# A change to a kernel

A Trainium2 kernel in Tile. Each change is traced through the code before it is run; then its result is given, and at the end why.

## The inputs

From the reference program:

~~~python
D_MODEL = 1024
BATCH = 1
SEQ = 512
DEPTH = 2
CHUNK = 64
N_A_LAYERS = DEPTH // 2
N_B_LAYERS = DEPTH - N_A_LAYERS
EPS = 1e-6
MA_HEADS = 8
MA_QK = 64
MA_V = D_MODEL // MA_HEADS
MA_CONV = 4
MA_QK_COLS = 2 * MA_HEADS * MA_QK
MA_PROJ = MA_QK_COLS + 2 * D_MODEL + 2 * MA_HEADS
SB_HEADS = 16
SB_DIM = D_MODEL // SB_HEADS
SB_BLOCK = 128
PEER_HEADS = 8
PEER_NKEYS = 128
PEER_EXPERTS = PEER_NKEYS * PEER_NKEYS
PEER_QDIM = 256
PEER_TOPK = 16
PEER_BLOCK = 128
kernel_name = 'hybrid_mlstm_stickbreaking_peer'
_drawn_inputs = setup_inputs
def setup_inputs(seed: int = 0) -> dict:
    key = jax.random.key(seed)
    ks = jax.random.split(key, 24)
    f32 = jnp.float32
    d = D_MODEL
    def nrm(k, shape, scale):
        return jax.random.normal(k, shape, f32) * scale
    def gain(k, shape):
        return 1.0 + 0.02 * jax.random.normal(k, shape, f32)
    if_base = jnp.concatenate([jnp.zeros((MA_HEADS,), f32), jnp.linspace(3.0, 6.0, MA_HEADS, dtype=f32)])
    return {
        'x': nrm(ks[0], (BATCH, SEQ, d), 1.0),
        'c': nrm(ks[1], (BATCH, d), 1.0),
        'ada_w': nrm(ks[2], (DEPTH, d, 6 * d), 0.5 * d ** -0.5),
        'ada_b': nrm(ks[3], (DEPTH, 6 * d), 0.01),
        'norm_mix_g': gain(ks[4], (DEPTH, d)),
        'norm_ffn_g': gain(ks[5], (DEPTH, d)),
        'ma_w_in': nrm(ks[6], (N_A_LAYERS, d, MA_PROJ), d ** -0.5),
        'ma_conv_w': nrm(ks[7], (N_A_LAYERS, MA_CONV, MA_QK_COLS), MA_CONV ** -0.5),
        'ma_b_if': if_base + nrm(ks[8], (N_A_LAYERS, 2 * MA_HEADS), 0.1),
        'ma_hnorm_g': gain(ks[9], (N_A_LAYERS, MA_HEADS, MA_V)),
        'ma_w_out': nrm(ks[10], (N_A_LAYERS, d, d), d ** -0.5),
        'kv_ada_w': nrm(ks[11], (d, 2 * d), 0.5 * d ** -0.5),
        'kv_ada_b': nrm(ks[12], (2 * d,), 0.01),
        'kv_norm_g': gain(ks[13], (d,)),
        'kv_w': nrm(ks[14], (d, 2 * d), d ** -0.5),
        'k_norm_g': gain(ks[15], (SB_DIM,)),
        'sb_w_q': nrm(ks[16], (N_B_LAYERS, d, d), d ** -0.5),
        'sb_q_norm_g': gain(ks[17], (N_B_LAYERS, SB_DIM)),
        'sb_w_out': nrm(ks[18], (N_B_LAYERS, d, d), d ** -0.5),
        'peer_w_q': nrm(ks[19], (DEPTH, d, PEER_HEADS * PEER_QDIM), d ** -0.5),
        'peer_sub_keys': nrm(ks[20], (DEPTH, 2, PEER_NKEYS, PEER_QDIM // 2), (PEER_QDIM // 2) ** -0.5),
        'peer_u': nrm(ks[21], (DEPTH, PEER_EXPERTS, d), d ** -0.5),
        'peer_v': nrm(ks[22], (DEPTH, PEER_EXPERTS, d), PEER_HEADS ** -0.5),
    }
def setup_inputs(seed=0):
    import zlib
    import numpy as np
    out = dict(_drawn_inputs(seed))
    spreads = {}
    factors = {'ada_b': 3.67,
     'norm_mix_g': 7.136,
     'norm_ffn_g': 4.581,
     'ma_hnorm_g': 8.0,
     'kv_ada_b': 8.0,
     'kv_norm_g': 8.0,
     'k_norm_g': 8.0,
     'sb_q_norm_g': 8.0}
    for name, (base, spread) in spreads.items():
        noise = np.random.default_rng([zlib.crc32(name.encode()), seed]).standard_normal(out[name].shape)
        drawn = base * np.exp(spread * noise) if base else spread * noise
        out[name] = __import__('jax').numpy.asarray(drawn.astype(out[name].dtype))
    for name, factor in factors.items():
        out[name] = (out[name] * factor).astype(out[name].dtype)
    return out
~~~

## The kernel

This version passes the check below. Parts that the changes do not touch are left out, as marked.

~~~python
from contextlib import ExitStack
import concourse.bass as bass
import concourse.tile as tile
from concourse import mybir
from concourse.masks import make_identity
F32 = mybir.dt.float32
F32R = mybir.dt.float32r
F16 = mybir.dt.float16
I32 = mybir.dt.int32
U32 = mybir.dt.uint32
AF = mybir.ActivationFunctionType
OP = mybir.AluOpType
AX = mybir.AxisListType
PSUM = bass.MemoryType.PSUM
DRAM = bass.MemoryType.DRAM
D = 1024
T = 512
KD = D // 128
EPS = 1e-6
NA = 128
LAYERS = 2
NGT = 1
ND = T - 128 * NGT
T0 = T - ND
NSUB = ND // 32
NGRP = NA // 4
GROW = NSUB * 128 + 32
NPRE = 68
RCHUNK = 2.0
KEEP = (4, 4)
DEPTH = 3
SHARE = (1, 3)
GSTEP = (6, 5, 4, 3, 2)
HLB = 3
CHUNK = 8
ROWS8 = ((0, 0), (0, 8), (1, 0), (2, 0))
NB4 = 13
NCAND = 8 * len(ROWS8) + 4 * NB4
GSCALE = 16384.0
MAGIC = 12582912.0
NEG = -3.0e38
TAP = None
def body(tc, nc, A, ctx):
    V, S, G, PE = nc.vector, nc.scalar, nc.gpsimd, nc.tensor
    const = ctx.enter_context(tc.tile_pool(name="const", bufs=1))
    xp = ctx.enter_context(tc.tile_pool(name="xp", bufs=1))
    wp = ctx.enter_context(tc.tile_pool(name="wp", bufs=3))
    dram = ctx.enter_context(tc.tile_pool(name="dram", bufs=1, space=DRAM))
    psA = ctx.enter_context(tc.tile_pool(name="psA", bufs=2, space=PSUM))
    def pp():
        return psA.tile([128, 512], F32, name="pp")
    cc = const.tile([128, KD], F32, name="cc")
    nc.sync.dma_start(cc, A["c"])
    csil = const.tile([128, KD], F32, name="csil")
    S.activation(csil, cc, AF.Silu)
    adab = const.tile([128, 14, KD], F32, name="adab")
    nc.sync.dma_start(adab[:, 0:12], A["ada_b"])
    nc.sync.dma_start(adab[:, 12:14], A["kv_ada_b"])
    mod = const.tile([128, 14, KD], F32, name="mod")
    gn = const.tile([128, 5, KD], F32, name="gn")
    nc.sync.dma_start(gn, A["gains"])
    geff = const.tile([128, 5, KD], F32, name="geff")
    ones = const.tile([128, 128], F32, name="ones")
    V.memset(ones, 1.0)
    eps = const.tile([128, 1], F32, name="eps")
    V.memset(eps, EPS)
    rt = const.tile([128, 4], F32, name="rt")
    scrap = const.tile([128, 1], F32, name="scrap")
    ident = const.tile([128, 128], F32, name="ident")
    make_identity(nc, ident)
    x = [xp.tile([128, T], F32, name=f"x{k}") for k in range(KD)]
    def hpair(pool):
        return [[pool.tile([128, T], F32R, name=f"h{a}{k}", bufs=1) for k in range(KD)] for a in "hl"]
    background = []
    def tick(n):
        for _ in range(min(n, len(background))):
            load, run = background.pop(0)
            load()
            if background:
                background[0][0]()
            run()
    def split(hi, lo, src, eng):
        S.copy(hi, src)
        eng.tensor_tensor(lo, src, hi.bitcast(F32), op=OP.subtract)
    def wload(ap, eng):
        raw = wp.tile([128, 1024], F32, name="wraw")
        nc.sync.dma_start(raw, ap)
        hi = wp.tile([128, 1024], F32R, name="whi", bufs=HLB)
        lo = wp.tile([128, 1024], F32R, name="wlo", bufs=HLB)
        split(hi, lo, raw, eng)
        return hi, lo
    def proj(ps, w, h, t0=0):
        (hi, lo), (hh, hl) = w, h
        n = 0
        for k in range(KD):
            ws = slice(k * 128, (k + 1) * 128)
            for a, b in ((hi, hh), (hi, hl), (lo, hh)):
                PE.matmul(ps, a[:, ws], b[k][:, t0:T], start=n == 0, stop=n == 3 * KD - 1)
                n += 1
    def proj_v(ap, vt, pool, h, ticks=0):
        hh, hl = h
        for half in range(2):
            pv = [pool.tile([128, 512], F32, name=f"pv{t}", bufs=1) for t in range(4)]
            for kk in range(4):
                hi, lo = wload(ap[half, kk], G)
                tick(ticks)
                for k2 in range(2):
                    k = 2 * kk + k2
                    ws = slice(k2 * 512, (k2 + 1) * 512)
                    for t in range(4):
                        ts = slice(t * 128, (t + 1) * 128)
                        for i, (a, b) in enumerate(((hh, hi), (hh, lo), (hl, hi))):
                            PE.matmul(pv[t], a[k][:, ts], b[:, ws], start=k == 0 and i == 0, stop=k == KD - 1 and i == 2)
            for t in range(4):
                S.copy(vt[t][:, half * 512:(half + 1) * 512], pv[t])
    def ada(j, ap, pool, ring=None, flush=False):
        def start():
            acc[j] = pool.tile([128, 1024], F32, name="acc", bufs=2)
        raw = {}
        def load(k):
            if k not in raw:
                raw[k] = ring[k % len(ring)] if ring else pool.tile([128, 1024], F32, name="araw", bufs=2)
                nc.sync.dma_start(raw[k], ap[k])
        def part(k):
            if k == 0:
                first = V.tensor_scalar(acc[j], raw[k], csil[:, 0:1], None, op0=OP.mult)
                if j in (2, 8):
                    tc.keep_in_program_order(first)
            else:
                V.scalar_tensor_tensor(acc[j], raw[k], csil[:, k:k + 1], acc[j], op0=OP.mult, op1=OP.add)
        def end():
            ps = pp()
            for k in range(KD):
                PE.matmul(ps[:, k:k + 1], acc[j][:, k * 128:(k + 1) * 128], ones[:, 0:1], start=True, stop=True)
            V.tensor_tensor(mod[:, j], ps[:, 0:KD], adab[:, j], op=OP.add)
            if j in scale_of:
                gain(scale_of[j], j)
        def step(k):
            def run():
                if k == 0:
                    start()
                part(k)
                if k == KD - 1:
                    ends.append(end)
                if ends and (k == 5 or k == KD - 1 and flush):
                    ends.pop(0)()
            return lambda: load(k), run
        return [step(k) for k in range(KD)]
    acc, sums, ends = {}, {}, []
    scale_of = {1: 0, 4: 1, 7: 2, 10: 3, 13: 4}
    def gain(i, j):
        V.scalar_tensor_tensor(geff[:, i], mod[:, j], 1.0, gn[:, i], op0=OP.add, op1=OP.mult)
    def square(ss, k, pool, eng=None):
        if k == 0 and eng:
            sums[0] = pool.tile([128, T], F32, name="sqs", bufs=1)
            S.activation(sums[0], x[k], AF.Square)
            return
        sq = pool.tile([128, T], F32, name="sq", bufs=2)
        S.activation(sq, x[k], AF.Square)
        if eng and k < KD - 2:
            eng.tensor_tensor(sums[0], sums[0], sq, op=OP.add)
            return
        for a in ([sums[0]] if eng and k == KD - 2 else []) + [sq]:
            for t in range(4):
                PE.matmul(ss[:, t:t + 1], a[:, t * 128:(t + 1) * 128], ones[:, 0:1],
                          start=t == 0 and a is (sums[0] if eng else sq) and k == (KD - 2 if eng else 0),
                          stop=k == KD - 1 and t == 3)
    def sqrt_ahead():
        tc.keep_in_program_order(S.activation(scrap, eps, AF.Sqrt))
    def rstd(ss, pin=False):
        S.activation(rt, ss[:, 0:4], AF.Sqrt, bias=eps, scale=1.0 / D)
        r = V.reciprocal(rt, rt)
        if pin:
            tc.keep_in_program_order(r)
    def across(pool):
        pr = pp()
        for t in range(4):
            PE.matmul(pr[:, t * 128:(t + 1) * 128], rt[:, t:t + 1].to_broadcast([128, 128]), ident, start=True, stop=True)
        rr = pool.tile([128, T], F32, name="rr", bufs=1)
        V.tensor_copy(rr, pr)
        return rr
    def in_order():
        return tc.manual_schedule(engines={nc.vector.engine, nc.scalar.engine, nc.gpsimd.engine})
    def scaled(i, k, xa):
        tc.keep_in_program_order(S.activation(xa[k], x[k], AF.Copy, scale=geff[:, i, k:k + 1]))
    def modulate(h, rr, i, xa, j, pool):
        for k in range(KD):
            u = pool.tile([128, T], F32, name="u", bufs=2)
            if k % 2:
                G.tensor_tensor(u, xa[k], rr, op=OP.mult)
            else:
                V.scalar_tensor_tensor(u, x[k], geff[:, i, k:k + 1], rr, op0=OP.mult, op1=OP.mult)
            sh = mod[:, j, k:k + 1]
            S.activation(h[0][k], u, AF.Identity, bias=sh)
            V.scalar_tensor_tensor(h[1][k], u, sh, h[0][k].bitcast(F32), op0=OP.add, op1=OP.subtract)
    def ada_of(l, j, pool, ring=None, flush=False):
        return ada(l * 6 + j, A["ada_w"][l, j], pool, ring, flush)
    def residual(e, ps, j):
        V.scalar_tensor_tensor(x[e], ps, mod[:, j, e:e + 1], x[e], op0=OP.mult, op1=OP.add)
    def out_proj(ap, j, h, pool, ticks=0):
        with tc.tile_pool(name="ss", bufs=1, space=PSUM) as sp:
            ss = sp.tile([128, 512], F32, name="ss")
            for e in range(KD):
                w = wload(ap[e], G)
                tick(ticks)
                ps = pp()
                proj(ps, w, h)
                residual(e, ps, j)
                square(ss, e, pool, G)
                if e == KD - 3:
                    sqrt_ahead()
            rstd(ss)
    def mlstm():
        with ExitStack() as st:
            keep = st.enter_context(tc.tile_pool(name="ml", bufs=1))
            s1 = st.enter_context(ExitStack())
            hin = s1.enter_context(tc.tile_pool(name="mlh", bufs=1))
            qk = [keep.tile([128, T], F32, name=f"qk{e}") for e in range(8)]
            vt = [keep.tile([128, D], F32, name=f"vt{t}") for t in range(4)]
            hx = hpair(hin)
            ahead = []
            with tc.tile_pool(name="nrm", bufs=1) as nrm:
                ss = pp()
                for k in range(KD):
                    square(ss, k, nrm)
                ms = ExitStack()
                ms.enter_context(tc.manual_schedule(engines={nc.tensor.engine, nc.vector.engine, nc.sync.engine}))
                for f in ada_of(0, 1, keep, vt):
                    f[0]()
                    f[1]()
                rstd(ss)
                rr = across(nrm)
                for k in range(KD):
                    G.tensor_tensor(qk[k], x[k], rr, op=OP.mult)
                steps = ada_of(0, 0, keep, vt, True)
                for f in steps[:6]:
                    f[0]()
                    f[1]()
                for k in range(KD):
                    S.activation(qk[k], qk[k], AF.Copy, scale=geff[:, 0, k:k + 1])
                for f in steps[6:]:
                    f[0]()
                    f[1]()
                ahead += [wload(A["w_gate"], G), wload(A["w_qk"][0], G), wload(A["w_qk"][1], G)]
                for k in range(KD):
                    sh = mod[:, 0, k:k + 1]
                    S.activation(hx[0][k], qk[k], AF.Identity, bias=sh)
                    V.scalar_tensor_tensor(hx[1][k], qk[k], sh, hx[0][k].bitcast(F32), op0=OP.add, op1=OP.subtract)
                ms.close()
            for j in range(2, 6):
                background.extend(ada_of(0, j, keep, flush=j == 5))
            for j in range(2):
                background.extend(ada_of(1, j, keep))
            for j in range(2):
                background.extend(ada(12 + j, A["kv_ada_w"][j], keep, flush=j == 1))
            oc = keep.tile([128, 64], F32, name="oc")
            V.memset(oc, 0.0)
            V.memset(oc[:, 32:33], 1.0)
            cw = keep.tile([128, 8, 4], F32, name="cw")
            nc.sync.dma_start(cw, A["conv"])
            hg = keep.tile([128, 8], F32, name="hg")
            nc.sync.dma_start(hg, A["hnorm"])
            bif = keep.tile([8, 2], F32, name="bif")
            nc.sync.dma_start(bif, A["b_if"])
            sel = keep.tile([8, 8, 128], F32, name="sel")
            for h in range(8):
                V.tensor_copy(sel[:, h], ident[0:8, h:h + 1].to_broadcast([8, 128]))
            early = ExitStack()
            row = early.enter_context(tc.tile_pool(name="mlrow", bufs=1))
            wk = early.enter_context(tc.tile_pool(name="mlc", bufs=2))
            if True:
                w = ahead.pop(0)
                ps = pp()
                proj(ps, w, hx)
                gi = row.tile([8, T], F32, name="gi")
                gf = row.tile([8, T], F32, name="gf")
                S.copy(gi, ps[0:8])
                S.copy(gf, ps[32:40])
                V.tensor_scalar(gi, gi, bif[:, 0:1], None, op0=OP.add)
                V.tensor_scalar(gf, gf, bif[:, 1:2], None, op0=OP.add)
                lf = row.tile([8, T], F32, name="lf")
                S.activation(lf, gf, AF.Abs)
                S.activation(lf, lf, AF.Exp, scale=-1.0)
                S.activation(lf, lf, AF.Ln, bias=ones[0:8, 0:1])
                V.scalar_tensor_tensor(lf, gf, 0.0, lf, op0=OP.min, op1=OP.subtract)
                mt = row.tile([8, T], F32, name="mt")
                V.tensor_tensor_scan(mt, lf, gi, 0.0, OP.add, OP.max)
                bb = row.tile([8, T], F32, name="bb")
                for I in range(4):
                    s = slice(I * 128, (I + 1) * 128)
                    V.tensor_tensor_scan(bb[:, s], lf[:, s], lf[:, s], 0.0, OP.add, OP.bypass)
                em = lf
                S.activation(em, mt, AF.Exp, scale=-1.0)
                rw = keep.tile([8, T], F32, name="rw")
                V.tensor_tensor(rw, bb, mt, op=OP.subtract)
                pairs = [(I, J) for I in range(4) for J in range(I, 4)]
                cb = row.tile([8, 10, 128], F32, name="cb")
                for n, (I, J) in enumerate(pairs):
                    if I == J:
                        s = slice(I * 128, (I + 1) * 128)
                        V.tensor_tensor(cb[:, n], gi[:, s], bb[:, s], op=OP.subtract)
                    else:
                        V.tensor_scalar(cb[:, n], cb[:, n - 1], bb[:, J * 128 - 1:J * 128], None, op0=OP.add)
            for e in range(8):
                w = ahead.pop(0) if ahead else wload(A["w_qk"][e], G)
                tick(2 if e else 0)
                ps = pp()
                proj(ps, w, hx)
                buf = wk.tile([128, T + 3], F32, name="cbuf")
                V.memset(buf[:, 0:3], 0.0)
                S.copy(buf[:, 3:T + 3], ps)
                cv = wk.tile([128, T], F32, name="cv")
                V.tensor_scalar(cv, buf[:, 3:T + 3], cw[:, e, 3:4], None, op0=OP.mult)
                for i in range(3):
                    V.scalar_tensor_tensor(cv, buf[:, i:T + i], cw[:, e, i:i + 1], cv, op0=OP.mult, op1=OP.add)
                S.activation(qk[e], cv, AF.Silu)
            pc = pp()
            for n in range(10):
                PE.transpose(pc[:, n * 8:(n + 1) * 8], cb[:, n], ident[0:8, 0:8])
            for J in range(4):
                PE.transpose(pc[:, 80 + J * 8:88 + J * 8], em[:, J * 128:(J + 1) * 128], ident[0:8, 0:8])
            cols = keep.tile([128, 14, 8], F32, name="cols")
            V.tensor_copy(cols.rearrange("p a b -> p (a b)"), pc[:, 0:112])
            early.close()
            wk = s1.enter_context(tc.tile_pool(name="mlw", bufs=2))
            with tc.tile_pool(name="mlpv", bufs=1, space=PSUM) as pvp:
                proj_v(A["w_v"], vt, pvp, hx, 2)
            og = [wk.tile([128, T], F32, name=f"og{e}", bufs=1) for e in range(8)]
            num = [keep.tile([128, T], F32, name=f"num{e}") for e in range(8)]
            def gate_steps():
                for e in range(8):
                    hi, lo = wload(A["w_o"][e], G)
                    ps = pp()
                    n = 0
                    for k in range(KD):
                        ws = slice(k * 128, (k + 1) * 128)
                        for a, b in ((hi, hx[0]), (hi, hx[1]), (lo, hx[0])):
                            PE.matmul(ps, a[:, ws], b[k], start=n == 0, stop=n == 3 * KD - 1)
                            n += 1
                            if n == 3 * KD:
                                S.copy(og[e], ps)
                            yield
            gates = gate_steps()
            def gate(n):
                for _ in range(n):
                    next(gates, None)
            with tc.tile_pool(name="mlps", bufs=1, space=PSUM) as pq:
                dn = pq.tile([64, T], F32, name="dn")
                def totals(h, *srcs):
                    for i, src in enumerate(srcs):
                        PE.matmul(dn[32 * i:32 * i + 32], oc[:, 32 - h:64 - h], src, start=h == 0, stop=h == 7)
                def rows_of(h):
                    rb = pq.tile([128, T], F32, name="rb", bufs=2)
                    PE.matmul(rb, sel[:, h], rw, start=True, stop=True)
                    return rb
                def scores_of(h, I):
                    e, r0 = h // 2, 64 * (h % 2)
                    rows = slice(r0, r0 + 64)
                    sp = pq.tile([128, T], F32, name="sp", bufs=2)
                    PE.matmul(sp[:, I * 128:T], qk[4 + e][rows, I * 128:I * 128 + 128], qk[e][rows, I * 128:T],
                              start=True, stop=True)
                    return sp
                def weights_of(h, I, rb, sp):
                    lo, s = I * 128, slice(I * 128, T)
                    Dm = wk.tile([128, T], F32, name="Dm")
                    for J in range(I, 4):
                        js = slice(J * 128, (J + 1) * 128)
                        n = pairs.index((I, J))
                        if I == J:
                            V.tensor_scalar(Dm[:, js], rb[:, js], cols[:, n, h:h + 1], 0.0, op0=OP.add, op1=OP.min)
                            S.activation(Dm[:, js], Dm[:, js], AF.Exp)
                        else:
                            S.activation(Dm[:, js], rb[:, js], AF.Exp, bias=cols[:, n, h:h + 1])
                    G.affine_select(Dm[:, lo:lo + 128], Dm[:, lo:lo + 128], pattern=[[1, 128]], compare_op=OP.is_ge,
                                    fill=0.0, base=0, channel_multiplier=-1)
                    Pm = wk.tile([128, T], F32, name=f"P{min(I, 1)}")
# ... lines 377 to 382 left out
                for h in range(8):
                    pn = pq.tile([128, T], F32, name="pn")
                    sps = [scores_of(h, 0), scores_of(h, 1)]
                    P0 = None
                    for I in range(4):
                        Pm = weights_of(h, I, rb, sps[I])
                        tick(1)
                        gate(GSTEP[I])
                        if I == 0 and late:
                            totals(h - 1, *late)
                        s = slice(I * 128, T)
# ... lines 394 to 396 left out
                        if I == 0:
                            P0 = Pm
                        else:
                            G.tensor_tensor(P0[:, s], P0[:, s], Pm[:, s], op=OP.add)
                    if h < 7:
# ... lines 402 to 404 left out
                    sq = wk.tile([128, T], F32, name="cv")
# ... lines 406 to 411 left out
                rows2 = keep.tile([8, 2, T], F32, name="rows2")
# ... lines 413 to 418 left out
                dm = keep.tile([128, 4, 8], F32, name="dm")
# ... lines 420 to 430 left out
            keep2 = st.enter_context(tc.tile_pool(name="ml2", bufs=1))
            wk = st.enter_context(tc.tile_pool(name="mlw2", bufs=2))
            hout = hpair(keep2)
            with tc.tile_pool(name="mlps2", bufs=2, space=PSUM) as pq:
                for h in range(8):
                    rb = pq.tile([128, T], F32, name="rb")
# ... lines 437 to 439 left out
                    y = wk.tile([128, T], F32, name="cv")
                    V.tensor_tensor(y, num[h], rb, op=OP.mult)
                    split(hout[0][h], hout[1][h], y, (V, G)[h % 2])
            tick(len(background))
            while ends:
                ends.pop(0)()
            out_proj(A["w_out"], 2, hout, wk)
    def stick():
        with ExitStack() as st:
            keep = st.enter_context(tc.tile_pool(name="sb", bufs=1))
            s1 = st.enter_context(ExitStack())
            hin = s1.enter_context(tc.tile_pool(name="sbh", bufs=1))
            wk = s1.enter_context(tc.tile_pool(name="sbw", bufs=2))
            hx = hpair(hin)
            hq = hpair(s1.enter_context(tc.tile_pool(name="sbq", bufs=1)))
            nrm = s1.enter_context(tc.tile_pool(name="sbn", bufs=1))
            kT = [keep.tile([128, T], F32, name=f"kT{e}") for e in range(8)]
            qT = [keep.tile([128, T], F32, name=f"qT{e}") for e in range(8)]
            for j in (2, 4, 3, 5):
                background.extend(ada_of(1, j, wk, flush=j == 5))
            g2 = keep.tile([128, 2], F32, name="g2")
            nc.sync.dma_start(g2, A["qk_gain"])
            V.tensor_scalar(g2[:, 1:2], g2[:, 1:2], 0.125, None, op0=OP.mult)
            oc = keep.tile([128, 2, 32], F32, name="oc2")
# ... lines 464 to 472 left out
            vt = [keep.tile([128, D], F32, name=f"sv{t}") for t in range(4)]
            nq = keep.tile([128, 4, 16], F32, name="nq")
            rq = keep.tile([128, 4, 16], F32, name="rq")
            with tc.tile_pool(name="sbps", bufs=1, space=PSUM) as pq:
                def head_sums(e, src, sqs, ss):
                    sq = wk.tile([128, T], F32, name="sq2", bufs=4)
                    S.activation(sq, src, AF.Square)
                    sqs.append(sq)
                    if e % 4 == 3:
                        for i in range(4):
                            PE.matmul(ss[32 * i:32 * i + 32], oc[:, e // 4], sqs.pop(0), start=e == 3, stop=e == 7)
                def head_rms(ss, dst):
                    rows = wk.tile([128, T], F32, name="sq2", bufs=4)
                    V.tensor_copy(rows, ss)
                    tp = pp()
                    for J in range(4):
                        PE.transpose(tp[:, J * 128:(J + 1) * 128], rows[:, J * 128:(J + 1) * 128], ident)
                    for g in range(2):
                        S.activation(dst[:, :, 8 * g:8 * g + 8].rearrange("p J (j r) -> p J j r", r=2),
                                     tp.rearrange("p (J j r) -> p J j r", J=4, j=4)[:, :, :, 2 * g:2 * g + 2],
                                     AF.Sqrt, bias=eps, scale=1.0 / 64.0)
                ssk = pq.tile([128, T], F32, name="ssk")
                ssq = pq.tile([128, T], F32, name="ssq")
                sqs = []
                for e in range(8):
                    w = wload(A["w_k"][e], G)
                    tick(2 if e else 0)
                    ps = pp()
                    proj(ps, w, hx)
# ... lines 502 to 514 left out
                rk = keep.tile([128, 4, 16], F32, name="rk")
# ... lines 516 to 520 left out
                for e in range(8):
                    ps = pp()
                    rx = wk.tile([128, 4, 2, 64], F32, name="rx", bufs=1)
# ... lines 524 to 528 left out
                proj_v(A["kv_v"], vt, pq, hx, 1)
            tick(len(background))
            s1.close()
            wk = st.enter_context(tc.tile_pool(name="sbw2", bufs=2))
            oh, ol = hpair(wk)
            with tc.tile_pool(name="sbps2", bufs=1, space=PSUM) as pq:
                def scores(h):
# ... lines 536 to 538 left out
                    for J in range(4):
                        n = (J + 1) * 128
                        js = slice(J * 128, n)
                        z = pq.tile([128, T], F32, name="z", bufs=3)
                        PE.matmul(z[:, :n], qT[e][rows, js], kT[e][rows, :n], start=True, stop=True)
                        p = wk.tile([128, n], F32, name=f"p{J}")
                        m = wk.tile([128, T], F32, name="m", bufs=3)
# ... lines 546 to 551 left out
                        ex = wk.tile([128, T + 1], F32, name="ex", bufs=3)
# ... lines 553 to 558 left out
                def turn(h, ps, aT):
                    b = h % 2
                    for J in range(4):
                        tp = pq.tile([128, 4, 128], F32, name="tp", bufs=2)
                        for I in range(J + 1):
                            PE.transpose(tp[:, I], ps[J][:, I * 128:(I + 1) * 128], ident)
                        if b:
                            dst = aT[:, J + 1, 0:J + 1]
                        else:
                            dst = aT[:, 0:J + 1, J]
                        if J == 3:
                            S.copy(dst, tp[:, 0:J + 1])
                        else:
                            V.tensor_copy(dst, tp[:, 0:J + 1])
                def mix(e, aT):
                    po = pq.tile([128, T], F32, name="po")
                    for I in range(4):
                        s = slice(I * 128, T)
                        for b in range(2):
                            a = aT[:, I + 1:5, I] if b else aT[:, I, I:4]
                            c = slice(64 * b, 64 * b + 64)
                            PE.matmul(po[c, s], vt[I][:, e * 128 + 64 * b:e * 128 + 64 * b + 64], a,
                                      start=I == 0, stop=I == 3)
                    S.copy(oh[e], po)
                    V.tensor_tensor(ol[e], po, oh[e].bitcast(F32), op=OP.subtract)
                ps = scores(0)
                aT = None
                for h in range(16):
                    nx = scores(h + 1) if h < 15 else None
                    if h % 2 == 0:
                        aT = wk.tile([128, 5, 4, 128], F32, name="aT")
# ... lines 590 to 594 left out
    iota = const.tile([128, 128], F16, name="iota")
    G.iota(iota, pattern=[[1, 128]], base=0, channel_multiplier=0, allow_small_or_imprecise_dtypes=True)
    def bc(a, *dims):
        return a.to_broadcast([128, *dims])
    def top16(m, ix, s):
        V.max(m[:, 0:8], s)
        V.max_index(ix[:, 0:8], m[:, 0:8], s)
        V.match_replace(s, m[:, 0:8], s, NEG)
        V.max(m[:, 8:16], s)
        V.max_index(ix[:, 8:16], m[:, 8:16], s)
    def route(t, tv, ti, sc, gdst, out):
        cd = sc.tile([128, 8, NCAND], F32, name="cd")
# ... lines 607 to 613 left out
        gt = sc.tile([128, 8, 16], F32, name="gt")
        px = sc.tile([128, 8, 16], U32, name="px")
# ... lines 616 to 618 left out
        eg = sc.tile([128, 8, 16], F32, name="eg")
# ... lines 620 to 623 left out
        def small(name, dt=F32):
            return sc.tile([128, 128], dt, name=name)
        def floor(dst, src, step):
            V.tensor_scalar(dst, src, 1.0 / step, -0.5 + 0.5 / step, op0=OP.mult, op1=OP.add)
            V.tensor_scalar(dst, dst, MAGIC, None, op0=OP.add)
            V.tensor_scalar(dst, dst, MAGIC, None, op0=OP.subtract)
# ... lines 630 to 662 left out
        t16 = sc.tile([128, 16, 16], F16, name="t16")
# ... lines 664 to 666 left out
        for n, src in enumerate((ii, jj)):
            pd = sc.tile([128, 128, 2], F16, name="pd")
            V.tensor_copy(pd, bc(src[:, :, None], 128, 2))
            yield 0.2
            eq = sc.tile([128, 128, 16], F16, name="eq", bufs=1)
# ... lines 672 to 686 left out
        sm = sc.tile([128, 8], F32, name="sm")
# ... lines 688 to 694 left out
    def peer(l):
        U, Vw, Ur, Vr = A["u"][l], A["v"][l], A["u_rows"][l], A["v"][l].rearrange("a p d -> (a p) d")
        Gd = dram.tile([NGRP, 128, GROW], F32, name=f"g{l}")
        keep = KEEP[l]
        with ExitStack() as st:
            kp = st.enter_context(tc.tile_pool(name="pk", bufs=1))
            ap = st.enter_context(tc.tile_pool(name="pact", bufs=3))
            htok = kp.tile([128, D], F32, name="htok")
            pidx = kp.tile([128, 128], I32, name="pidx")
            pg = kp.tile([128, 128], F32, name="pg")
            held = [kp.tile([128, 4, ND], F32, name=f"sp{g}") for g in range(keep)]
            spd = {g: dram.tile([128, 4 * ND], F32, name=f"spd{l}_{g}") for g in range(keep, NPRE // 4)}
            h = hpair(kp)
            identr = kp.tile([128, 128], F32R, name="identr")
            V.tensor_copy(identr, ident)
            with tc.tile_pool(name="pnrm", bufs=1) as nrm:
                xa = [nrm.tile([128, T], F32, name=f"xa{k}") for k in range(KD)]
# ... lines 712 to 716 left out
            with ExitStack() as s1:
                lst = s1.enter_context(tc.tile_pool(name="plst", bufs=1))
                tv = [lst.tile([128, 16, 16], F32, name=f"tv{t}") for t in range(4)]
                ti = [lst.tile([128, 16, 16], U32, name=f"ti{t}") for t in range(4)]
                with tc.tile_pool(name="pq", bufs=2) as sc, tc.tile_pool(name="pqs", bufs=1, space=PSUM) as pq:
                    keys = sc.tile([128, 2, 128], F32, name="keys", bufs=1)
                    nc.sync.dma_start(keys, A["keys"][l])
                    for e in range(16):
# ... lines 725 to 727 left out
                        qf = sc.tile([128, T], F32, name="qf")
                        S.copy(qf, ps)
                        sp = pq.tile([128, 4, 128], F32, name="sp", bufs=2)
                        for t in range(4):
                            PE.matmul(sp[:, t], qf[:, t * 128:(t + 1) * 128], keys[:, e % 2], start=True, stop=True)
                        sf = sc.tile([128, 4, 128], F32, name="sf", bufs=4)
# ... lines 734 to 736 left out
                pq = s1.enter_context(tc.tile_pool(name="pps", bufs=1, space=PSUM))
                sc = s1.enter_context(tc.tile_pool(name="psc", bufs=1))
                gp = s1.enter_context(tc.tile_pool(name="pg", bufs=2))
                i4 = bc(iota.rearrange("p (a b) -> p a b", b=2)[:, None], CHUNK, 64, 2)
                def pairs(o):
                    return o.rearrange("p t (a b) -> p t a b", b=2)
                parts, nxt = [], [0]
                def fetch():
                    if nxt[0] == NPRE:
                        return
                    raw = wp.tile([128, 1024], F32, name="wraw")
                    nc.sync.dma_start(raw, U[nxt[0]])
                    hi = wp.tile([128, 1024], F32R, name="whi", bufs=HLB)
                    S.copy(hi, raw)
                    parts.append([raw, hi, None])
                    nxt[0] += 1
                def remainder():
                    for p in parts[:1]:
                        if p[2] is None:
                            p[2] = wp.tile([128, 1024], F32R, name="wlo", bufs=HLB)
                            V.tensor_tensor(p[2], p[0], p[1].bitcast(F32), op=OP.subtract)
                def early_acts():
                    for a in range(NPRE):
                        _, hi, lo = parts.pop(0)
                        fetch()
                        ps = pq.tile([128, ND], F32, name="ua", bufs=3, padded_shape=[128, 512])
                        n = 0
                        for k in range(KD):
                            ws = slice(k * 128, (k + 1) * 128)
                            for p, q in ((hi, h[0]), (hi, h[1]), (lo, h[0])):
# ... lines 767 to 770 left out
                                if n == 3 * KD:
                                    if a // 4 < keep:
                                        S.activation(held[a // 4][:, a % 4], ps, AF.Gelu)
                                    else:
                                        ga = ap.tile([128, ND], F32, name="ga")
# ... lines 776 to 779 left out
                def run(n):
                    for _ in range(n):
                        next(acts, None)
                s1.enter_context(tc.manual_schedule(engines={nc.tensor.engine, nc.vector.engine, nc.scalar.engine}))
                def routed(t):
                    gg = sc.tile([128, 128], F32, name="gg")
                    keys = []
                    yield from route(t, tv[t], ti[t], sc, gg, keys)
                    tp = pq.tile([128, 3, 128], F32, name="tp")
                    for i, s in enumerate((*keys, gg)):
                        PE.transpose(tp[:, i], s, ident)
                    aT, bT = (lst.tile([128, 128, 2], F16, name=n, bufs=2) for n in ("aT", "bT"))
                    g16 = lst.tile([128, 128], F16, name="g16")
                    gs, gh, gl = (lst.tile([128, 128], F32, name=n, bufs=2) for n in ("gs", "gh", "gl"))
                    g2 = lst.tile([128, 128, 2], F16, name="g2", bufs=2)
# ... lines 795 to 805 left out
                def gathered():
                    keys = []
                    yield from route(0, tv[0], ti[0], sc, pg, keys)
                    V.scalar_tensor_tensor(pidx, keys[0], 128.0, keys[1], op0=OP.mult, op1=OP.add)
                    yield 0.2
                def advance(gen, us):
                    while us > 0:
                        d = next(gen, None)
                        if d is None:
                            return False
                        us -= d
                    return True
                heads, ahead = {}, [0]
                fetch()
                fetch()
# ... lines 821 to 829 left out
                while advance(gen, 3.0):
                    run(24)
                    ahead[0] += 1
                def expand(t, o):
                    aT, bT, gh, gl, g2 = heads[t]
                    def dup(s):
                        return bc(s[:, o:o + CHUNK][:, :, None, :], CHUNK, 64, 2)
                    oB = gp.tile([128, CHUNK, 128], F16, name="oB", bufs=3)
                    oA = gp.tile([128, CHUNK, 128], F16, name="oA", bufs=2)
                    oH = gp.tile([128, CHUNK, 128], F16, name="oH", bufs=2)
                    oL = gp.tile([128, CHUNK, 128], F16, name="oL", bufs=2)
# ... lines 841 to 849 left out
                def scale(oB, oA, oH, oL, gl, o):
                    for n in range(*SHARE):
                        S.activation(oL[:, n], oA[:, n], AF.Copy, scale=gl[:, o + n:o + n + 1])
                def place(s, c, stg, oB, oA, oH, oL, gl, o):
                    for j in range(CHUNK // 4):
                        gps = pq.tile([128, 4, 128], F32, name="gps", bufs=2)
                        for i in range(4):
                            n = 4 * j + i
                            PE.matmul(gps[:, i], oB[:, n], oH[:, n], start=True, stop=False)
                            PE.matmul(gps[:, i], oB[:, n], oL[:, n], start=False, stop=True)
                        k = c * CHUNK + 4 * j
                        S.activation(stg[:, :, k:k + 4], gps.rearrange("p t a -> p a t"), AF.Copy, scale=1.0 / GSCALE)
                    if c == 32 // CHUNK - 1:
                        nc.scalar.dma_start(Gd[:, :, s * 128:(s + 1) * 128].rearrange("g p c -> p g c"),
                                            stg.rearrange("p (g a) t -> p g (a t)", a=4))
                late = None
                chunks, sofar, ran = (4 - NGT) * 128 // CHUNK, 0, 0
                rest = 24 * (NPRE - ahead[0]) - 12
                def share():
                    n = rest * sofar // (2 * chunks) - ran
                    run(n)
                    return n
                for t in range(NGT, 4):
                    gen = routed(t + 1) if t < 3 else gathered()
                    for sub in range(4):
                        stg = gp.tile([128, 128, 32], F32, name="stg")
# ... lines 876 to 889 left out
            with ExitStack() as s1:
                yq = s1.enter_context(tc.tile_pool(name="py", bufs=1, space=PSUM))
                vp = s1.enter_context(tc.tile_pool(name="pv", bufs=2))
                nt = ND // 128
                y = [[yq.tile([128, 512], F32, name=f"y{t}_{d}") for d in range(2)] for t in range(nt)]
                pre, post = list(range(NPRE // 4)), list(range(NPRE // 4, NGRP))
                order = []
                for n, g in enumerate(post):
                    order.append(g)
                    while pre and len(pre) > (NPRE // 4) * (1 - (n + 1) / len(post)):
                        order.append(pre.pop(0))
                order += pre
                uw = vp.tile([128, 128], F32, name="uw", bufs=1)
                yt = vp.tile([128, D], F32, name="yt", bufs=1)
                def gather(rows, n):
                    r = vp.tile([128, D], F32, name="rows", bufs=4)
                    tc.keep_in_program_order(G.indirect_dma_start(
                        out=r, out_offset=None, in_=rows,
                        in_offset=bass.IndirectOffsetOnAxis(ap=pidx[:, n:n + 1], axis=0)))
                    return r
                def gather_u(n):
                    r = gather(Ur, n)
                    V.scalar_tensor_tensor(r, r, 1.0, htok, op0=OP.mult, op1=OP.mult, accum_out=uw[:, n:n + 1])
                def gather_w():
                    S.activation(uw, uw, AF.Gelu)
                    V.tensor_tensor(uw, uw, pg, op=OP.mult)
                def gather_v(n):
                    r = gather(Vr, n)
                    if n == 0:
                        V.tensor_scalar(yt, r, uw[:, 0:1], None, op0=OP.mult)
                    else:
                        V.scalar_tensor_tensor(yt, r, uw[:, n:n + 1], yt, op0=OP.mult, op1=OP.add)
                todo = [(gather_u, n) for n in range(128)] + [(gather_w,)] + [(gather_v, n) for n in range(128)]
                total, spread, step = len(todo), NA - NPRE - 1 - DEPTH, 0
                def act(a, ga):
                    hi, lo = wload(U[a], V)
                    ps = pp()
                    n = 0
                    for k in range(KD):
                        ws = slice(k * 128, (k + 1) * 128)
                        for p, q in ((hi, h[0]), (hi, h[1]), (lo, h[0])):
                            PE.matmul(ps[:, :ND], p[:, ws], q[k][:, T0:T], start=n == 0, stop=n == 3 * KD - 1)
                            n += 1
                    S.activation(ga, ps[:, :ND], AF.Gelu)
                flat = [4 * g + i for g in order for i in range(4)]
                gbs, gas = {}, {}
                def gload(g):
                    gbs[g] = vp.tile([128, NSUB, 4, 32], F32, name="gb")
                    nc.sync.dma_start(gbs[g].rearrange("p s a t -> p (s a t)"), Gd[g, :, 0:NSUB * 128])
                    if g < keep:
                        gas[g] = held[g]
                    elif g < NPRE // 4:
                        gas[g] = vp.tile([128, 4, ND], F32, name="ga4")
                        nc.sync.dma_start(gas[g].rearrange("p a n -> p (a n)"), spd[g])
                def weights(a):
# ... lines 945 to 948 left out
                    else:
                        ga = ap.tile([128, ND], F32, name="ga")
                        act(a, ga)
                    W = vp.tile([128, ND], F32, name="W", bufs=2)
                    V.tensor_tensor(W.rearrange("p (s t) -> p s t", t=32), ga.rearrange("p (s t) -> p s t", t=32),
                                    gbs[a // 4][:, :, a % 4], op=OP.mult)
                    Wh = vp.tile([128, ND], F32R, name="Wh", bufs=DEPTH + 1)
                    Wl = vp.tile([128, ND], F32R, name="Wl", bufs=DEPTH + 1)
# ... lines 957 to 959 left out
                for n, a in enumerate(flat):
                    vh, vl = wload(Vw[a], V)
                    Wh, Wl = ready.pop(0)
                    if n + DEPTH < NA:
                        ready.append(weights(flat[n + DEPTH]))
                        step += flat[n + DEPTH] >= NPRE
                    while todo and len(todo) > total * (1 - step / spread):
                        f, *args = todo.pop(0)
                        f(*args)
                    for t in range(nt):
                        ts = slice(t * 128, (t + 1) * 128)
                        for i, (wa, vb) in enumerate(((Wh, vh), (Wh, vl), (Wl, vh))):
                            for d in range(2):
                                PE.matmul(y[t][d], wa[:, ts], vb[:, d * 512:(d + 1) * 512], start=n == 0 and i == 0,
                                          stop=n == NA - 1 and i == 2)
                for f, *args in todo:
                    f(*args)
# ... lines 977 to 980 left out
                for t in range(nt):
                    o = vp.tile([128, D], F32, name="rows", bufs=4)
# ... lines 983 to 986 left out
                for k in range(KD):
# ... lines 988 to 991 left out
                    if l + 1 < LAYERS:
                        sqs.append(vp.tile([128, T], F32, name=f"sq{k}", bufs=1))
# ... lines 994 to 996 left out
                if l + 1 < LAYERS:
                    for k in (5, 6):
                        V.tensor_tensor(sqs[4], sqs[4], sqs[k], op=OP.add)
                    for i, k in enumerate((0, 4, 7)):
                        for t in range(4):
                            PE.matmul(y[0][0][:, t:t + 1], sqs[k][:, t * 128:(t + 1) * 128], ones[:, 0:1],
                                      start=i == 0 and t == 0, stop=i == 2 and t == 3)
                    rstd(y[0][0])
    for k in range(KD):
# ... lines 1006 to 1015 left out
def layout(inputs):
    import numpy as np
    I = {k: np.asarray(v) for k, v in inputs.items()}
    def cc(a):
        return np.ascontiguousarray(a)
    def wt(w):
        return cc(w.reshape(8, 128, w.shape[1] // 128, 128).transpose(2, 1, 0, 3).reshape(-1, 128, 1024))
    def wv(w):
        return cc(w.reshape(4, 2, 128, 2, 512).transpose(3, 0, 2, 1, 4).reshape(2, 4, 128, 1024))
    def col(g):
        return cc(g.reshape(-1, 8, 128).transpose(2, 0, 1))
# ... lines 1027 to 1061 left out
def build(nc, arrays):
    A = {n: nc.dram_tensor("in_" + n, a.shape, mybir.dt.from_np(a.dtype), kind="ExternalInput").ap()
         for n, a in arrays.items()}
    A["out"] = nc.dram_tensor("out_x", (128, 8, 512), F32, kind="ExternalOutput").ap()
    for n in ("u", "u_rows", "v"):
        A[n] = [A[f"{n}{l}"] for l in range(LAYERS)]
    with tile.TileContext(nc, schedule_with_timeline_sim=True) as tc:
        with ExitStack() as ctx:
            body(tc, nc, A, ctx)
def kernel(**inputs):
    import numpy as np
    import concourse.bacc as bacc
    from concourse.bass_utils import run_bass_kernel_spmd as run
    arrays = layout(inputs)
    nc = bacc.Bacc("TRN2", target_bir_lowering=False, num_devices=1)
    build(nc, arrays)
    r = run(nc, [{"in_" + n: a for n, a in arrays.items()}], core_ids=[0])
    o = r.results[0]["out_x"]
    return np.ascontiguousarray(o.transpose(1, 0, 2).reshape(1024, 512).T)[None]
~~~

## The check

Each version is built for the chip and then run in the instruction-level simulator with its race detector on. The run must end, and the outputs must be finite and agree with the reference within bounds. A version can fail by a data race, a semaphore race, a deadlock, NaN or inf, wrong values, a read of memory that it has not written, or a refusal by the build. The simulator fills memory that was never written with NaN and refuses most reads of bytes that still belong to an earlier tile. Tile gives a tile its slot at its first write; tiles of one tag take their slots in the order in which the code first writes them, while other ready work may be reordered; a deadlock over slots is found when the kernel is built. The race detector takes semaphore waits and drains, with what follows from them, as order. Queue order serves between TensorE's matmuls and transposes, except in the row-tile case below; on another engine it does not order a compute instruction's write after an earlier compute instruction's read, whatever the distance. It also counts as data races, when nothing orders them, two engines on one PSUM bank and 32-partition quadrant, reads included; two matmuls from different row tiles of one tiling mode into one bank and quadrant; and two Pool instructions in which different Q7 cores both read or both write the same 16 partitions, the cores being counted from each operand's start partition. A wait on an engine's compute instruction covers its earlier compute instructions. Most reads of SBUF or PSUM bytes last written under another tensor's name are refused, padding included.

## Change 1, to the kernel above

~~~diff
--- before.py
+++ after.py
@@ -76,8 +76,8 @@
         for _ in range(min(n, len(background))):
             load, run = background.pop(0)
             load()
-            if background:
-                background[0][0]()
+            for ahead, _ in background[:2]:
+                ahead()
             run()
     def split(hi, lo, src, eng):
         S.copy(hi, src)
@@ -119,7 +119,7 @@
         raw = {}
         def load(k):
             if k not in raw:
-                raw[k] = ring[k % len(ring)] if ring else pool.tile([128, 1024], F32, name="araw", bufs=2)
+                raw[k] = ring[k % len(ring)] if ring else pool.tile([128, 1024], F32, name="araw", bufs=3)
                 nc.sync.dma_start(raw[k], ap[k])
         def part(k):
             if k == 0:
@@ -142,7 +142,7 @@
                 part(k)
                 if k == KD - 1:
                     ends.append(end)
-                if ends and (k == 5 or k == KD - 1 and flush):
+                if ends and (k == 6 or k == KD - 1 and flush):
                     ends.pop(0)()
             return lambda: load(k), run
         return [step(k) for k in range(KD)]
~~~

### Trace

1. The diff, hunk by hunk.
- Hunk 1, `tick`: the lookahead calls the load of the next two background steps instead of one. It touches tag `araw` and the `nc.sync` DMA queue.
- Hunk 2, `load`: `araw` ([128, 1024] F32) goes from `bufs=2` to `bufs=3`, in pools `keep` (mlstm) and `wk` (stick). The `ring` branch is unchanged.
- Hunk 3, `step`: a pending `end` is popped at `k == 6` instead of `k == 5`. It touches `acc` (`bufs=2`), PSUM tag `pp`, `mod`, `geff`.

2. Does the name `ahead` in `tick` clobber the list `ahead` of `mlstm`? It is assigned inside `tick`, so it is local there. `_` is rebound by the inner loop, but the outer `range` iterator does not read it. Neither name leaks.

3. Slots of `araw`. Number the background steps s = 0, 1, ... with slot s mod 3 in the plain case.
- First trip: loads 0, 1, 2, then run 0. Three tiles in three slots.
- Second trip: load 1 is skipped by `if k not in raw`, load 2 likewise, load 3 needs the slot of 0, whose only reader `part(0)` is already traced.
- Middle, s = 7: loads 8 and 9 belong to the next `ada`, with its own `raw` dict, the same tag; live are 7, 8, 9.
- Last, s = 63: `background[:2]` is empty.
Each tile is written by `dma_start(raw[k], ap[k])` before `part(k)` reads it, and each load waits only on a run traced earlier. No cycle over slots follows.

4. The `ring` path in the manual schedule. With `vt` as a ring of 4, `f[0]()` then `f[1]()` are called directly, so hunks 1 and 2 do not reach it. For j = 1: `end` is appended at k = 7, no flush. For j = 0: `steps[:6]` runs k = 0..5. In the passing code k = 5 pops the `end` of j = 1, which runs `V.tensor_tensor(mod[:, j], ...)` and, as `scale_of[1] = 0`, `gain(0, 1)`, the write `V.scalar_tensor_tensor(geff[:, i], mod[:, j], 1.0, gn[:, i], ...)` of `geff[:, 0]`.

5. After hunk 3, does that write still precede its first read? In `steps[:6]` k never equals 6, and k = 7 is not reached, so nothing is popped. The next traced lines are `S.activation(qk[k], qk[k], AF.Copy, scale=geff[:, 0, k:k + 1])` for k = 0..7. The pop comes only in `steps[6:]`, at k = 6. Is there another writer of `geff`? The tile comes from `const.tile([128, 5, KD], F32, name="geff")` with no DMA or memset; `gain` is its only printed writer, called only from `end`, and this `end` is the first in the kernel. Dependencies follow trace order, so the eight ScalarE reads have no earlier write to wait on, and the later `gain(0, 1)` is placed behind them as a write after read. The 32 bytes per partition of `geff[:, 0]` are read unwritten, on every schedule.

6. How does that show? These are also the first accesses of the tile at all, and a tile gets its slot at its first write. A read of unwritten bytes is a listed failure. If the read were let through, the NaN fill would enter `qk`, then `hx` through `S.activation(hx[0][k], qk[k], AF.Identity, bias=sh)`, and everything after. Whether the builder objects to a tile read before its first write is something the Trainium skill does not say.

7. Hunk 3 elsewhere. For j = 0, k = 7 with `flush` appends and pops its own `end`, so `mod[:, 0]` is written before `sh = mod[:, 0, k:k + 1]` is used. In the background, the `end` of j is popped at k = 6 of its successor, or with `flush` at its own k = 7, and `acc` two steps on is started at k = 0 of the one after; two slots suffice. `tick(len(background))` and `while ends: ends.pop(0)()` drain the rest before `out_proj(A["w_out"], 2, ...)`. In `stick`, j = 2, 4, 3 are popped by their successors and 5 by `flush`, all by `tick(len(background))`; the readers between lie partly in left-out lines.

8. Space. `araw` grows by 4096 bytes per partition in `keep` and in `wk`. Several lines of those phases are left out, so only a rough total is formed. A rough count at the attention phase of mlstm (`wp` 36, `x` 16, `hx` 32, `qk` 16, `vt` 16, `num` 16, `og` 16, `acc` 8, `araw` 12 KiB, plus about 25 KiB of smaller tiles) gives about 193 KiB, under the roughly 208 KiB usable by the Trainium skill's "SBUF — State Buffer".

9. Weighing. The read of `geff[:, 0]` before `gain(0, 1)` is certain and falls in the first norm of the kernel. A refusal for space or for the unwritten tile is possible but rests on unseen matter. NaN ranks second, as the consequence of the same read. The forecast is a failure on the read of never-written `geff`.

Verdict before the run: it reads memory that it has not written, or goes out of bounds (chance of passing: 2 in 100).

### Result

The version read memory that it had not written, or went out of bounds.

~~~text
RuntimeError: Attempt to read data for sbuf tensor geff_79 (id: 11) accessed memory that's uninitialized
~~~

## Trying a fix

Step 5 found it: geff_79 in the message is tile geff, read at geff[:, 0] before gain(0, 1). The split after six steps must move with the pop at k == 6, so steps[:7] and steps[7:] keep the new pop point.

~~~diff
--- before.py
+++ after.py
@@ -234,10 +234,10 @@
                     G.tensor_tensor(qk[k], x[k], rr, op=OP.mult)
                 steps = ada_of(0, 0, keep, vt, True)
-                for f in steps[:6]:
+                for f in steps[:7]:
                     f[0]()
                     f[1]()
                 for k in range(KD):
                     S.activation(qk[k], qk[k], AF.Copy, scale=geff[:, 0, k:k + 1])
-                for f in steps[6:]:
+                for f in steps[7:]:
                     f[0]()
                     f[1]()
~~~

With steps[:7], k = 6 pops the first end, so gain(0, 1) writes geff[:, 0] before the eight ScalarE reads; k = 7 still flushes mod[:, 0] before sh uses it. Tile sizes stay as in the version that already built and reached the simulator, so the third araw buffer fits. Remaining risk is a second fault hidden behind the first, in the background loads or in left-out lines; it looks small. Chance of passing: 93 in 100.

The patched version passed the check.

The run confirms that a split after seven steps orders `gain(0, 1)` before the first reads of `geff[:, 0]`; the patched version was not run on a chip. It cures the fault and keeps every hunk. It gives up a little freedom: the ScalarE scaling now also stands behind the multiply-add of k = 6 in VectorE's manual order. Restoring `k == 5` in `step` would be another place, at the price of hunk 3.

## Why change 1 failed

The deciding rule comes from the code and the message: bytes must be written before they are read, and dependencies follow trace order, so a write traced after a read cannot feed it. In the original kernel the pop at `k == 5` protected these lines, because it is the last step of `steps[:6]`.

A chip would be harmed (not run): by the code, ScalarE would scale `qk` by stale SBUF bytes, which flow into `hx`.

The trace in hindsight. The forecast was right, and step 5 decided it. The result settles the doubt of step 6: the build accepts a tile read before its first write, and the simulator stops at the read, before NaN spreads. It settles step 8 too: the build found space, and the patched version keeps `bufs=3` and the two-step lookahead, which agrees with step 3 in the simulator. Step 8 rested on a guess, "about 25 KiB of smaller tiles"; its listed terms sum to 168 KiB, 193 with the guess. Step 7 rested partly on left-out lines of `stick`; the first run stopped before testing it, and the patched version, which keeps `k == 6`, passed with it.

To carry over. When a change moves the step at which a deferred closure is popped, check each caller that slices the same steps by a fixed index, such as `steps[:6]`, and confirm that the closure's write is still traced before the first read placed after the slice.
